# A change to a kernel

A Trainium2 kernel in raw Bass. Each change is traced through the code before it is run; then its result is given, and at the end why.

## The inputs

From the reference program:

~~~python
D_MODEL = 1024
BATCH = 1
SEQ = 512
DEPTH = 2
DEC_BATCH = 8
DEC_SEQ = 8
PAST_LEN = 1024
PAGE_SIZE = 128
N_A_LAYERS = DEPTH // 2
N_B_LAYERS = DEPTH - N_A_LAYERS
D_FF = 2816
CONV_WIDTH = 31
CONV_INNER = D_MODEL
GROUPS = ((128, 1), (512, 4), (2048, 16))
N_GROUPS = 3
HEADS_PER_GROUP = 8
HEAD_DIM = 64
ATTN_WIDTH = HEADS_PER_GROUP * HEAD_DIM
Q_WIDTH = N_GROUPS * ATTN_WIDTH
KV_WIDTH = N_GROUPS * 2 * ATTN_WIDTH
N_BUCKETS = 32
MAX_DISTANCE = 2048
QBLOCK = 128
EPS = 1e-6
NEG_INF = -1e30
kernel_name = "yoco_conformer_dilated_attn_step"
_drawn_inputs = setup_inputs
def setup_inputs(seed: int = 0) -> dict:
    key = jax.random.key(seed)
    ks = jax.random.split(key, 24)
    def nrm(k, shape, scale):
        return jax.random.normal(k, shape, jnp.float32) * scale
    def buf(w):
        return min(w, PAST_LEN)
    kvshape = (2, HEADS_PER_GROUP, HEAD_DIM)
    return {
        "x_prompt": nrm(ks[0], (BATCH, SEQ, D_MODEL), 1.0),
        "x_sample": nrm(ks[1], (DEC_BATCH, DEC_SEQ, D_MODEL), 1.0),
        "state_conv": nrm(ks[2], (N_A_LAYERS, DEC_BATCH, CONV_WIDTH - 1, CONV_INNER), 0.5),
        "cache_kv_w128": nrm(ks[3], (DEC_BATCH, buf(GROUPS[0][0])) + kvshape, 1.0),
        "cache_kv_w512": nrm(ks[4], (DEC_BATCH, buf(GROUPS[1][0])) + kvshape, 1.0),
        "cache_kv_w2048": nrm(ks[5], (DEC_BATCH, buf(GROUPS[2][0])) + kvshape, 1.0),
        "norms": 1.0 + nrm(ks[6], (DEPTH, 3, D_MODEL), 0.02),
        "ffn_w_in": nrm(ks[7], (DEPTH, 2, D_MODEL, 2 * D_FF), D_MODEL ** -0.5),
        "ffn_w_out": nrm(ks[8], (DEPTH, 2, D_FF, D_MODEL), D_FF ** -0.5),
        "conv_w_pw1": nrm(ks[9], (N_A_LAYERS, D_MODEL, 2 * CONV_INNER), D_MODEL ** -0.5),
        "conv_b_pw1": nrm(ks[10], (N_A_LAYERS, 2 * CONV_INNER), 0.02),
        "conv_w_dw": nrm(ks[11], (N_A_LAYERS, CONV_WIDTH, CONV_INNER), CONV_WIDTH ** -0.5),
        "conv_b_dw": nrm(ks[12], (N_A_LAYERS, CONV_INNER), 0.02),
        "conv_ln_g": 1.0 + nrm(ks[13], (N_A_LAYERS, CONV_INNER), 0.02),
        "conv_ln_b": nrm(ks[14], (N_A_LAYERS, CONV_INNER), 0.02),
        "conv_w_pw2": nrm(ks[15], (N_A_LAYERS, CONV_INNER, D_MODEL), CONV_INNER ** -0.5),
        "conv_b_pw2": nrm(ks[16], (N_A_LAYERS, D_MODEL), 0.02),
        "norm_kv": 1.0 + nrm(ks[17], (D_MODEL,), 0.02),
        "w_kv": nrm(ks[18], (D_MODEL, KV_WIDTH), D_MODEL ** -0.5),
        "attn_w_q": nrm(ks[19], (N_B_LAYERS, D_MODEL, Q_WIDTH), D_MODEL ** -0.5),
        "attn_w_o": nrm(ks[20], (N_B_LAYERS, ATTN_WIDTH, D_MODEL), ATTN_WIDTH ** -0.5),
        "rel_bias": nrm(ks[21], (N_BUCKETS, N_GROUPS * HEADS_PER_GROUP), 0.5),
        "norm_final": 1.0 + nrm(ks[22], (D_MODEL,), 0.02),
    }
def setup_inputs(seed=0):
    import zlib
    import numpy as np
    out = dict(_drawn_inputs(seed))
    spreads = {}
    factors = {'conv_ln_g': 4.029,
     'conv_ln_b': 4.637,
     'conv_b_pw2': 2.859,
     'norm_kv': 8.162,
     'norm_final': 8.045}
    for name, (base, spread) in spreads.items():
        noise = np.random.default_rng([zlib.crc32(name.encode()), seed]).standard_normal(out[name].shape)
        drawn = base * np.exp(spread * noise) if base else spread * noise
        out[name] = __import__('jax').numpy.asarray(drawn.astype(out[name].dtype))
    for name, factor in factors.items():
        out[name] = (out[name] * factor).astype(out[name].dtype)
    return out
~~~

## The kernel

This version passes the check below. Parts that the changes do not touch are left out, as marked.

~~~python
import concourse.bass as bass
from concourse import mybir
import numpy as np
f32, f32r = mybir.dt.float32, mybir.dt.float32r
ALU, ACT, AX = mybir.AluOpType, mybir.ActivationFunctionType, mybir.AxisListType
P = 128
D, FF, SEQ, NB, NT = 1024, 2816, 512, 8, 8
SMP = NB * NT
TOK = SEQ + SMP
HALF = TOK // 2
KD, KF = D // P, FF // P
CW = 31
CD = 3
CP = KD - CD
# ... lines 15 to 30 left out
C1, C2, C0, CN = 0, 512, 1024, 1152
SC = CN + 3 * NT
# ... lines 33 to 35 left out
MTILES = dict(pw1=16, pw2=0, kv=0, q=12, wo=0)
CB = {ph: sum(CHUNKS[x] for x in _W_PHASES[:n]) for n, ph in enumerate(_W_PHASES)}
MB = {ph: sum(MTILES[x] for x in _W_PHASES[:n]) for n, ph in enumerate(_W_PHASES)}
NEXT_SIZE = dict.fromkeys(_W_PHASES)
NEXT_SIZE["pw1"] = SIZE["pw2"]
BLK = 4 * P
SEGS, NU = 2, KF // 2
FFN = {f"ffn{n}": n for n in range(4)}
KINDS = (("SA", "SB", "A1", "A2"), ("A1", "A2", "SA", "SB"))
def split_table(g):
    order = [(what, 0) for what in KINDS[g]]
    for u in range(NU):
        if u:
            order.append(("SB", u))
        if u + 1 < NU:
            order += [("A1", 1), ("A2", 1)] if u == 0 else [("A3", u + 1)]
            order.append(("SA", u + 1))
    order += [("out", m) for m in range(KD)]
    return {what: q + 1 for q, what in enumerate(order)}
FIRST = (("P1", "P6", "P5", "P2", "P7", "P4", "P3"), ("P1", "P4", "P2", "P5", "P6", "P7", "P3"))
def product_table(g):
    order = [(x, 0) for x in FIRST[g]]
    for u in range(1, NU):
        order += [(x, u) for x in ("P1", "P2", "P4", "P6", "P7", "P5", "P3")]
    return {what: q + 1 for q, what in enumerate(order)}
def load_table():
    count, place = [0, 0, 0], {}
    for n in range(4):
        for t in range(SEGS * (NU + KD)):
            g, j = divmod(t, NU + KD)
            slot = (t + 2) % 3
            count[slot] += 64 if j < NU else 16
            place[n, g, j] = (slot, count[slot])
    return place
# ... lines 70 to 76 stand in the diff
    return (SEGS * n + g) * len(SPLIT[g]) + SPLIT[g][what, u]
def product_no(n, g, what, u):
    return (SEGS * n + g) * len(PRODUCT[g]) + PRODUCT[g][what, u]
def unit_no(n, g, u):
    return (SEGS * n + g) * NU + u + 1
def out_no(n, g, m):
    return (SEGS * n + g) * KD + m + 1
def term_no(n, p, x):
    base = 3 * (KD // 2) * n
    if n == 2:
        return base + (2 * p + x if x < 3 else KD + p + 1)
    return base + 3 * p + x
def bucket(dist):
    d = np.maximum(dist, 1).astype(np.float32)
    large = 16 + (np.log(d / np.float32(16)) / np.float32(np.log(2048 / 16)) * 16).astype(np.int32)
    return np.where(dist < 16, dist, np.minimum(large, 31))
def bias_onehots():
    one = np.zeros((33, R_LEN), np.float32)
    def put(col, ok, dist):
        one[np.where(ok, bucket(np.where(ok, dist, 0)), 32), col] = 1.0
    y = np.arange(R0_LEN)
    n = SEQ - 1 - y
    put(y, (n >= 0) & (n <= WIN[0]), n)
    y = np.arange(R1_LEN)
    n = P - 1 - y
    put(R0_LEN + y, n >= 0, 4 * n)
    put(R0_LEN + R1_LEN + y, (n >= 0) & (n % 4 == 0), 4 * n)
    hot, bad = np.zeros((2, P, SC), np.float32), np.zeros((NT, SC), np.float32)
    for t in range(NT):
        dist = np.full(SC, -1)
        p = np.arange(CACHE[1])
        dist[C1:C2] = np.where((CACHE[1] + t - p) % DIL[1] == 0, CACHE[1] + t - p, -1)
        m, tt = np.arange(512) // 8, np.arange(512) % 8
        dist[C2:C0] = np.where(tt == t, PAST - 16 * m, -1)
        dist[C0:CN] = CACHE[0] + t - np.arange(P)
        for g in range(3):
            lag = t - np.arange(NT)
            dist[CN + g:SC:3] = np.where((lag >= 0) & (lag % DIL[g] == 0), lag, -1)
        top = np.full(SC, WIN[0])
        top[C1:C2], top[C2:C0] = WIN[1], WIN[2]
        ok = (dist >= 0) & (dist <= top)
        c = np.arange(SC)[ok]
        hot[t // 4, 32 * (t % 4) + bucket(dist[ok]), c] = 1.0
        bad[t, ~ok] = 1.0
    rows = np.zeros((NT, P), np.float32)
    for t in range(NT):
        for j in range(PAIRS):
            rows[t, [32 * j + t, 32 * j + NT + t]] = NEG
# ... lines 125 to 152 left out
    for q, (what, engine) in enumerate(order):
# ... lines 154 to 160 left out
        self.engine, self.sem, self.n, self.i, self.per = engine, sem, 0, None, 0
# ... lines 162 to 164 left out
    def wait(self, back=0):
# ... lines 166 to 172 left out
def trunk_program(nc, I, O):
# ... lines 174 to 248 left out
    UE = 30 + SEQ + NB * (30 + NT)
# ... lines 250 to 264 left out
    Rsb, sbias0 = place("Rsb", [24, R_LEN]), place("sbias0", [P, SC])
# ... lines 266 to 269 left out
    E2 = place("E2", [P, 2, SC])
    e_at.append(at[0])
    Ebad = place("Ebad", [NT, SC])
# ... lines 273 to 276 left out
    relE, relq, selm = place("relE", [33, 24]), place("relq", [P, 24]), place("selm", [NT, P])
    relEh, relEl, relqh, relql, selmh = (place("relEh", [33, 24], f32r), place("relEl", [33, 24], f32r),
                                         place("relqh", [P, 24], f32r), place("relql", [P, 24], f32r),
                                         place("selmh", [NT, P], f32r))
# ... lines 281 to 297 left out
    sPA, sPB, sS, pT, oT = (place("sPA", [P, 2, PW + 1]), place("sPB", [P, 2, PW + 1]), place("sS", [P, SC]),
# ... lines 299 to 302 left out
    sbias, kTs, kT, vinB, bTB = (place("sbias", [P, SC]), place("kTs", [P, PAIRS, SC]), place("kT", [P, 2, 12, P]),
# ... lines 304 to 314 left out
    ps = nc.alloc_psum_tensor("ps", [P, 8, 512], f32)
# ... lines 316 to 331 left out
    sbd = nc.dram_tensor("sbd", (P, SC), f32, kind="Internal").ap()
    kvs = nc.dram_tensor("kvs", (TOK, 6 * AW), f32, kind="Internal").ap()
    kvs3 = kvs.rearrange("t (g x) -> (t g) x", g=3)
    names = """par_in norms_in gain_t gain_ready xa_copied xs_t x_in0 x_in1 bias_in st_in rvec_out sbd_out sbias_in kv_out0 kv_out1 kv_copy cache_copy
        state_copy conv_out y_out w_h w_ready pe_chunk wo_even evac x_ready h_h h_ready
# ... lines 337 to 339 left out
        consts_ready par_t par_ready x_t b_mm b_ev sel_ready glu_done st_t st_ready u_ready u_t u_ev
# ... lines 341 to 344 left out
    S = {n: nc.alloc_semaphore(n) for n in names}
# ... lines 346 to 363 left out
    def parts(what, n, g, u, x):
        r = slot_row(n, g, u)
        if what[0] == "A":
            a, b = {"A1": (0, 1), "A2": (1, 3), "A3": (0, 3)}[what]
            return hlA[:, a:b, x], blk[:, r + a:r + b]
        a = 0 if what == "SA" else 2
# ... lines 370 to 401 left out
    def _(sp):
# ... lines 403 to 414 left out
                         ).then_inc(S["par_in"], 16)
            for row, name in ((B_DW, "conv_b_dw"), (LN_G, "conv_ln_g"), (LN_B, "conv_ln_b"), (B_PW2, "conv_b_pw2")):
                sp.dma_start(parR[row:row + 1, :], I[name]).then_inc(S["par_in"], 16)
            for a, b in ((W_DW, W_DW + 16), (W_DW + 16, NPAR)):
                sp.dma_start(parR[a:b, :], I["conv_w_dw"][0, a - W_DW:b - W_DW]).then_inc(S["par_in"], 16)
        def chunk(ph, i, s, first=False):
            src = chunk_source(sp, ph, i, s)
            if not first:
                sp.wait_ge(S["w_ready"], i * 4 + (CB[ph] + s - 3))
            k, n = src.shape[1], src.shape[2]
            sp.dma_start(wst[:, s, 0:k * n].rearrange("p (k n) -> p k n", n=n), src).then_inc(w_in[s], 16)
        def load(n, g, j):
            slot, _ = LOAD[n, g, j]
            if j < NU:
                w = I["ffn_w_in"][n // 2, n % 2].rearrange("(k e p) n -> p e k n", p=P, e=2)
                raw, c = blk[:, RAW + 4 * slot:RAW + 4 * slot + 4], (NU * g + j) * P
                for up, rows in enumerate((raw[:, 0:3:2], raw[:, 3:0:-2])):
                    for e in range(2):
                        sp.dma_start(rows[:, e].rearrange("p (k n) -> p k n", n=P),
                                     w[:, e, :, c + up * FF:c + up * FF + P]).then_inc(S[f"f_in{slot}"], 16)
            else:
                w = I["ffn_w_out"][n // 2, n % 2].rearrange("(k p) n -> p k n", p=P)
                m = j - NU
                sp.dma_start(raws[:, slot, 0:NU * P].rearrange("p (k n) -> p k n", n=P),
                             w[:, NU * g:NU * (g + 1), m * P:(m + 1) * P]).then_inc(S[f"f_in{slot}"], 16)
        def loads(n):
            for t in range(SEGS * (NU + KD)):
                g, j = divmod(t, NU + KD)
                if t < 3:
                    if n:
                        sp.wait_ge(S["f_ready"], split_no(n - 1, 1, "out", KD - 1))
                        if t:
                            ph = ("", "pw2", "kv", "wo")[n]
                            sp.wait_ge(S["pe_chunk"], CB[ph] + CHUNKS[ph] - 2 + t)
# ... lines 449 to 454 stand in the diff
                    parameters()
        def after_units(n, ph):
            sp.wait_ge(S["f_ready"], split_no(n, 1, "SB", NU - 1))
            for s in range(4):
                if s == 2:
                    sp.wait_ge(S["fo_mm"], out_no(n, 1, KD - 2))
                chunk(ph, 0, s, first=True)
        def stream(ph, start=0):
            n = CHUNKS[ph] // 4
            if n - start == 1:
                for s in range(4):
                    chunk(ph, start, s)
            else:
                with sp.Fori(start, n) as i:
                    for s in range(4):
                        chunk(ph, i, s)
        loads(0)
        after_units(0, "pw1")
        sp.wait_ge(S["fo_mm"], out_no(0, 1, KD - 1))
        sp.dma_start(stR[:], I["state_conv"][0].rearrange("(h b) t n -> (b t) h n", h=2)).then_inc(S["st_in"], 16)
        sp.dma_start(relE[0:32, :], I["rel_bias"]).then_inc(S["rel_in"], 16)
        for q in range(4):
            sp.dma_start(relq[32 * q:32 * q + 32, :], I["rel_bias"]).then_inc(S["rel_in"], 16)
        sp.dma_start(selm[:], I["unseen_rows"]).then_inc(S["rel_in"], 16)
        def spread(ct):
            n = ct - CD
            sp.wait_ge(S["u_ready"], ct + 1)
            if n == 0:
                sp.wait_ge(S["st_ready"], KD)
            if n >= 2:
                sp.wait_ge(S["conv_mm"], n - 1)
            for g in range(2):
                for q in range(NQ):
                    sp.dma_start(uV[32 * q:32 * q + 32, n % 2, g, :], ucat[32 * g:32 * g + 32, ct, q:q + VW]
# ... lines 489 to 512 left out
        sp.wait_ge(S["b_ev"], 6)
# ... lines 514 to 545 left out
        def fresh(dst, b, kv, sem):
            r0 = (SEQ + NT * b) * 3
            sp.dma_start(dst, kvs3[r0:r0 + 24, kv * AW:(kv + 1) * AW]).then_inc(sem, 16)
        def key_rows(b, x):
            if x == 0:
                sp.dma_start(kc[:, 0:4, :], c512[b, :, :, 0, :]).then_inc(S["kc_in0"], 16)
            elif x == 1:
                for k in range(4):
                    sp.dma_start(kc[:, 4 + k, :], c2048[b, k, :, 0:NT, 0, :]).then_inc(S["kc_in1"], 16)
# ... lines 555 to 557 left out
        def value_rows(b, x):
# ... lines 559 to 561 left out
            elif x == 1:
                for k in range(4):
                    sp.dma_start(vc[b % 2][:, 4 + k, :], c2048[b, k, :, 0:NT, 1, :]).then_inc(sem, 16)
# ... lines 565 to 618 left out
        sp.wait_ge(S["conv_out"], 16 * 9)
# ... lines 620 to 628 left out
    def _(pool):
# ... lines 630 to 642 left out
        def shift_cache(g, entries=range(NB), ph=None, start=0, every=0):
            for at_, b in enumerate(entries):
# ... lines 645 to 648 left out
                n = CACHE[g] - NT
                src = I[f"cache_kv_w{WIN[g]}"][b, NT:CACHE[g]].rearrange("t v h d -> t (v h d)")
# ... lines 651 to 656 left out
        pool.dma_start(O["conv_sample"][0, :, 0:CW - 1 - NT], I["state_conv"][0, :, NT:]).then_inc(S["state_copy"], 16)
# ... lines 658 to 673 left out
        for tg in range(2):
            for t4 in range(4):
                t = 4 * tg + t4
                q = slice(32 * t4, 32 * t4 + 32)
                for x, rel in enumerate((relqh, relql)):
                    dst = sel[q, x, tg, :, :].rearrange("p g (j x) -> p g j x", j=PAIRS)[:, :, :, t:t + NT + 1:NT]
# ... lines 680 to 685 left out
        for n in range(CP):
# ... lines 687 to 694 left out
        for b in range(NB):
            if b == 0:
                pool.wait_ge(S["u_ev"], 4)
                pool.dma_start(O["conv_prompt"][0, 0], cst[0:30, 0, :]).then_inc(S["conv_out"], 16)
            pool.dma_start(O["conv_sample"][0, b, CW - 1 - NT:], cst[b * NT:(b + 1) * NT, 1, :]
                           ).then_inc(S["conv_out"], 16)
# ... lines 701 to 711 left out
        for g in range(3):
# ... lines 713 to 716 left out
            pool.dma_start(O[f"kv{g}_sample"][:, CACHE[g] - NT:].rearrange("b t v h d -> b t (v h d)"),
                           kvs[SEQ:TOK, cols].rearrange("(b t) n -> b t n", t=NT)).then_inc(S["kv_copy"], 16)
# ... lines 719 to 729 left out
    def _(act):
# ... lines 731 to 799 left out
        def unit_high(n, g, what, u):
            if u:
                users = {"A1": ("P1",), "A2": ("P2", "P4"), "A3": ("P1", "P2", "P4"), "SA": ("P6", "P7"),
                         "SB": ("P5", "P3")}[what]
# ... lines 804 to 809 left out
            else:
                act.wait_ge(S["sums"], 3 * (unit_no(n, g, u) - 1) + (2 if what == "SA" else 3))
# ... lines 812 to 828 left out
        def units_start(n, g, kinds=None):
            for what in kinds or KINDS[g]:
                unit_high(n, g, what, 0)
        def units(n, g):
# ... lines 833 to 841 left out
            for u in range(NU):
                if u:
                    unit_high(n, g, "SB", u)
# ... lines 845 to 855 left out
                if u == 0:
                    unit_high(n, g, "A1", 1)
                    unit_high(n, g, "A2", 1)
# ... lines 859 to 868 left out
                if u + 1 < NU:
                    unit_high(n, g, "SA", u + 1)
# ... lines 871 to 877 left out
        def outputs(n, g):
# ... lines 879 to 889 left out
                        gain_high(AFTER[n], m)
                        square(AFTER[n], m)
            if g == 0:
                units_start(n, 1)
        def feed_forward(n):
            for g in range(SEGS):
                units(n, g)
                outputs(n, g)
        act.dma_start(parR[NORM:NORM + 6, :], I["norms"].rearrange("a b n -> (a b) n")).then_inc(S["norms_in"], 16)
        def token_sums(*tiles):
            act.wait_ge(S["x_in0"], 32)
            act.wait_ge(S["x_in1"], 32)
            for t in tiles:
                r = P if t < 4 else SMP
                if t:
                    me.wait()
                me.mark(nc.scalar.activation(junk[0:r, :], xr[0:r, t, :], ACT.Square, accum_out=rstdT[0:r, t:t + 1]))
        def terms_high(p):
            for k in range(2):
                term_high(0, p, k)
        def splits_high(p):
            for x in (1, 2, 3):
                term_split_high(0, p, x)
        def x_tile(k):
            act.wait_ge(S["x_t"], k + 1)
            nc.scalar.copy(tokens(xT, k)[:, 0:SEQ], ps[:, X_BANK[k], :]).then_inc(S["xa_copied"], 1)
        act.wait_ge(S["consts_ready"], 1)
        root_table()
        x_tile(0)
        x_tile(1)
        act.wait_ge(S["gain_ready"], 1)
        terms_high(0)
        x_tile(2)
        x_tile(3)
# ... lines 924 to 941 stand in the diff
        std("pw1")
        def conv_out(n):
            act.wait_ge(S["conv_mm"], n + 1)
            o, b = tokens(cT, CD + n), par[:, CD + n:CD + n + 1, B_DW]
            nc.scalar.activation(o[:, 0:SEQ], ps[:, 0, :], ACT.Identity, bias=b)
            nc.scalar.activation(o[:, SEQ:TOK], ps[:, 1, 0:SMP], ACT.Identity, bias=b).then_inc(S["cp_ready"], 1)
        for ct in range(KD):
            for v in range(2):
                c = CB["pw1"] + 2 * ct + v + 2
                if CB["pw1"] + 2 < c < CB["pw1"] + 16:
                    split_high(c, c % 4, SIZE["pw1"])
            if 2 <= ct <= CD:
                t = ct - 1
                act.wait_ge(S["u_ready"], ct)
                nc.scalar.activation(tokens(cT, t)[:, 0:SEQ], ucat[:, t, 0:SEQ], ACT.Identity, scale=column(t, W_DW),
                                     bias=column(t, B_DW))
                nc.scalar.activation(tokens(cT, t)[:, SEQ:TOK].rearrange("p (b t) -> p b t", b=NB),
                                     us[:, t, :, 0:NT], ACT.Identity, scale=column(t, W_DW),
                                     bias=column(t, B_DW)).then_inc(S["tap_first"], 1)
            act.wait_ge(S["evac"], MB["pw1"] + 2 * ct + 6)
            nc.scalar.activation(tb[:], tb[:], ACT.Sigmoid, bias=column(ct, B_PW1 + 1)).then_inc(S["glu_done"], 1)
            if ct == 0:
                act.wait_ge(S["rel_in"], 16 * 6)
                act.wait_ge(S["rel_void"], 1)
                nc.scalar.copy(relEh[:], relE[:]).then_inc(S["bias_h"], 1)
                nc.scalar.copy(relqh[:], relq[:]).then_inc(S["bias_h"], 1)
                nc.scalar.copy(selmh[:], selm[:]).then_inc(S["bias_h"], 1)
            elif ct == KD - 1:
                act.wait_ge(S["u_ready"], KD)
                nc.scalar.copy(un[:].rearrange("p k (b t) -> p k b t", b=NB), us[:, :, :, 30:30 + NT]
                               ).then_inc(S["un_ready"], 1)
                for c in range(CB["pw2"], CB["pw2"] + 2):
                    split_high(c, c % 4, NEXT_SIZE["pw1"])
            if ct > CD:
                conv_out(ct - 1 - CD)
        for n in range(4):
            rows = 30 if n < 2 else SMP
            act.wait_ge(S["u_t"], n + 1)
            nc.scalar.copy(cst[0:rows, n // 2, n % 2 * 512:(n % 2 + 1) * 512], ps[0:rows, 4 + n, :]
# ... lines 981 to 989 stand in the diff
        act.wait_ge(S["b_mm"], 1)
        for n, (a, b) in enumerate(R_PIECE):
            c = n * 512
            nc.scalar.mul(Rsb[:, c:b], ps[0:24, 4 + n, c - a:b - a], -1.0).then_inc(S["b_ev"], 1)
        for k in range(KD):
            act.wait_ge(S["cc_ready"], k + 1)
            if k >= 2:
                act.wait_ge(S["var_mm"], k - 1)
            nc.scalar.activation((ta, tb)[k % 2][:], cT[:, k], ACT.Square).then_inc(S["csq_ready"], 1)
        act.wait_ge(S["var_mm"], KD)
        nc.scalar.activation(rstd4, ps[:, 0, 0:TOK // 4], ACT.Sqrt, scale=1.0 / D, bias=eps[:, 0:1]
                             ).then_inc(S["lnstd_ready"], 1)
        act.wait_ge(S["b_mm"], 2)
        nc.scalar.mul(sbias0[:, C2:C0], ps[:, 1, :], -1.0).then_inc(S["b_ev"], 1)
        for k in range(KD):
            act.wait_ge(S["ln_in"], k + 1)
            me.mark(nc.scalar.activation(cT[:, k], cT[:, k], ACT.Silu, scale=par[:, k:k + 1, LN_G],
                                         bias=par[:, k:k + 1, LN_B]))
            me.wait()
            nc.scalar.copy(cH[:, k], cT[:, k]).then_inc(S["h_h"], 1)
        for m in range(KD):
            c = CB["pw2"] + m + 2
            split_high(c, c % 4, SIZE["pw2"] if m < KD - 2 else NEXT_SIZE["pw2"])
            p, k = divmod(m, 2)
            term_high(1, p, k)
            square("ffn1_in", m)
            for x in ((1,), (2, 3))[k]:
                term_split_high(1, p, x)
            if m == 2:
                act.wait_ge(S["b_mm"], 3)
                nc.scalar.mul(sbias0[:, C1:C2], ps[:, 7, :], -1.0).then_inc(S["b_ev"], 1)
                nc.scalar.mul(sbias0[:, C0:CN], ps[:, 6, 0:P], -1.0)
                for g in range(3):
                    a = P + 3 * NT * g
                    nx = nc.scalar.mul(sbias0[:, CN + g:SC:3], ps[:, 6, a + g:a + 3 * NT:3], -1.0)
                nx.then_inc(S["b_ev"], 1)
            if m == KD - 3:
                act.wait_ge(S["conv_out"], 16 * 9)
                act.wait_ge(S["rvec_out"], 16)
                act.wait_ge(S["sbd_out"], 16)
                units_start(1, 0, ("SA", "SB"))
                act.wait_ge(S["w_ready"], CB["pw2"] + CHUNKS["pw2"])
                units_start(1, 0, ("A1", "A2"))
# ... lines 1033 to 1039 left out
        for n in range(6):
            for s in range(4):
# ... lines 1042 to 1044 left out
                if n == 5 and s == 2:
                    act.wait_ge(S["w_ready"], CB["kv"] + CHUNKS["kv"])
                    units_start(2, 0)
# ... lines 1048 to 1070 left out
        def keys_sample(e, x, j):
            q, _, _ = TURN["ks", e, x, j]
            a, n = ((C1, 512), (C2, 512), (C0, SC - C0))[x]
# ... lines 1074 to 1113 left out
        units_start(3, 0, ("SA", "SB"))
# ... lines 1115 to 1119 left out
        for m in range(KD + 1):
# ... lines 1121 to 1130 left out
            if m == 4:
                act.wait_ge(S["w_ready"], CB["wo"] + CHUNKS["wo"])
                units_start(3, 0, ("A1",))
            elif m == 5:
                units_start(3, 0, ("A2",))
# ... lines 1136 to 1147 left out
    def _(dve):
# ... lines 1149 to 1197 left out
        def unit_low(n, g, what, u):
            dve.wait_ge(S["f_h"], split_no(n, g, what, u))
            o, a = parts(what, n, g, u, 1)
            h, _ = parts(what, n, g, u, 0)
            nc.vector.tensor_tensor(o, a, h.bitcast(f32), ALU.subtract).then_inc(S["f_ready"], 1)
# ... lines 1203 to 1208 left out
            nc.vector.tensor_tensor(o, a, h.bitcast(f32), ALU.subtract).then_inc(S["f_ready"], 1)
        def sums_1_3(n, g, u):
            slot, count = LOAD[n, g, u]
            if u:
                dve.wait_ge(S["f_ready"], split_no(n, g, "SB", u - 1))
            elif g:
                dve.wait_ge(S["f_ready"], split_no(n, 0, "SB", NU - 1))
# ... lines 1216 to 1234 left out
        def units_start(n, g, kinds=None):
            for what in kinds or KINDS[g]:
                unit_low(n, g, what, 0)
        def units(n, g):
            B = P_BANK
            def sums_of_first(u):
                no = unit_no(n, g, u)
                dve.wait_ge(S["f_mm"], max(product_no(n, g, "P2", u), product_no(n, g, "P6", u)))
                dve.wait_ge(S["p1_copied"], no)
                nc.vector.tensor_tensor(cs[:, 1:3], ps[:, B["P6"]:B["P2"] + 1, 0:HALF],
                                        cs[:, 0:1].broadcast_to([P, 2, HALF]), ALU.add).then_inc(S["c11_out"], 1)
# ... lines 1246 to 1251 left out
            def up_sums(u):
                dve.wait_ge(S["f_mm"], product_no(n, g, "P4", u))
                dve.wait_ge(S["u34_out"], unit_no(n, g, u))
                nc.vector.tensor_tensor(tb[:, ::-1], ps[:, B["P5"]:B["P4"] + 1, 0:HALF],
                                        cs[:, 4:5].broadcast_to([P, 2, HALF]), ALU.add).then_inc(S["c22_out"], 1)
            def gate_sum(u):
                no = unit_no(n, g, u)
                dve.wait_ge(S["f_mm"], product_no(n, g, "P3", u))
                dve.wait_ge(S["u34_out"], no)
                nc.vector.tensor_tensor(cs[:, 3], ps[:, B["P3"], 0:HALF], cs[:, 5], ALU.add
                                        ).then_inc(S["c12_out"], 1)
            def gate_scale(u):
                dve.wait_ge(S["c12_out"], unit_no(n, g, u))
                if u == 0 and g == 0:
                    dve.wait_ge(S["std_ready"], ROUND[f"ffn{n}_in"])
                nc.vector.tensor_tensor(ta[:], cs[:, 2:4], rstd[:], ALU.mult).then_inc(S["silu_in"], 1)
            def gated(u):
                dve.wait_ge(S["c22_out"], unit_no(n, g, u))
                dve.wait_ge(S["silu_done"], unit_no(n, g, u))
                nc.vector.tensor_tensor(tb[:], ta[:], tb[:], ALU.mult).then_inc(S["act_in"], 1)
            def act_low(u):
                dve.wait_ge(S["act_h"], unit_no(n, g, u))
                nc.vector.tensor_tensor(actL[:, u], tb[:], actH[:, u].bitcast(f32), ALU.subtract
                                        ).then_inc(S["act_ready"], 1)
            def all_sums(u):
                sums_1_3(n, g, u)
                sum_2(n, g, u)
                sum_4(n, g, u)
            for u in range(NU):
                more = u + 1 < NU
                if u:
                    gate_sum(u - 1)
                    if u == 1 and g == 0:
                        unit_low(n, g, "SB", u)
# ... lines 1286 to 1292 stand in the diff
                    gated(u - 1)
                elif g == 0:
                    if n in ROOT:
                        dve.wait_ge(S["root_done"], ROOT[n])
                        nc.vector.reciprocal(rstdT[:, 0:TT], rstdT[:, 0:TT]).then_inc(S["inv_done"], 1)
                else:
                    unit_low(n, g, "A1", 1)
                if more and not (u == 1 and g == 0):
                    all_sums(u + 1)
                if u:
                    act_low(u - 1)
                if u == 0 and g == 0:
                    unit_low(n, g, "A1", 1)
                    sums_of_first(u)
                    unit_low(n, g, "A2", 1)
                    sums_of_second(u)
                    up_sums(u)
                    unit_low(n, g, "SA", 1)
                elif u == 0:
                    sums_of_first(u)
                    sums_of_second(u)
                    unit_low(n, g, "A2", 1)
                    unit_low(n, g, "SA", 1)
                    up_sums(u)
                else:
                    if u == 1 and g == 0:
                        pass
                    elif more:
# ... lines 1321 to 1332 stand in the diff
            gated(NU - 1)
            act_low(NU - 1)
        def outputs(n, g):
            for m in range(KD):
                if g == 0 and m == KD - 3:
                    units_sums(n, 1)
                if g == 1 and m >= KD - 2 and AFTER[n] != "final":
                    c = m - (KD - 2)
                    split_low(CB[AFTER[n]] + c, c, SIZE[AFTER[n]])
                dve.wait_ge(S["fo_mm"], out_no(n, g, m))
                if m >= 2:
                    dve.wait_ge(S["x_ready"], KD * XV[f"ffn{n}" if g == 0 else AFTER[n]] + m - 1)
                nc.vector.scalar_tensor_tensor(px[m % 2], pair(2 + m % 2), 0.5, rstd[:], ALU.mult, ALU.mult
                                               ).then_inc(S["px_ready"], 1)
                out_low(n, g, m + 2)
                if g == 0 and m == KD - 1:
                    units_start(n, 1, ("SA", "SB"))
                dve.wait_ge(S["px_ready"], out_no(n, g, m))
                nc.vector.tensor_tensor(xT[:, m], xT[:, m], px[m % 2], ALU.add).then_inc(S["x_ready"], 1)
                if g == 1:
                    gain_low(AFTER[n], m)
                elif m == KD - 2:
                    units_start(n, 1, ("A1", "A2"))
        def feed_forward(n):
            for g in range(SEGS):
                units(n, g)
                outputs(n, g)
        nc.vector.memset(void[:], 0.0).then_inc(S["evac"], 4)
        nc.vector.memset(ones[:], 1.0)
        nc.vector.memset(rstdT[:], 1.0)
        nc.vector.memset(eps[:], EPS).then_inc(S["consts_ready"], 1)
        dve.wait_ge(S["gain_t"], 1)
        nc.vector.tensor_copy(par[:, :, NORM:NORM + 6], ps[:, 7, 0:KD * 6].rearrange("p (k n) -> p k n", k=KD)
                              ).then_inc(S["gain_ready"], 1)
        def sample_part(g):
            dve.wait_ge(S["xs_t"], g + 1)
            if g != 2:
                dve.wait_ge(S["xa_copied"], 6 if g == 3 else 2 * g + 2)
            o = xT[:, 2 * g:2 * g + 2].rearrange("p k a b -> p k (a b)")[:, :, SEQ:TOK]
            nc.vector.tensor_copy(o, ps[:, XS_BANK[g], 0:2 * SMP].rearrange("p (k n) -> p k n", k=2)
                                  ).then_inc(S["x_ready"], 2)
        def sums_of(p):
            for k in range(2):
                term_sums(0, p, k)
        def splits_low(p):
            for x in (1, 2, 3):
                term_split_low(0, p, x)
        def x_tiles(g):
            for k in (2 * g, 2 * g + 1):
                dve.wait_ge(S["x_t"], k + 1)
                nc.vector.tensor_copy(tokens(xT, k)[:, 0:SEQ], ps[:, X_BANK[k], :])
            sample_part(g)
        sample_part(0)
        sums_of(0)
        sample_part(1)
# ... lines 1388 to 1400 stand in the diff
        nc.vector.tensor_copy(par[:, :, NORM + 6:], ps[:, 4, 0:KD * NPAR].rearrange("p (k n) -> p k n", k=KD)
                              [:, :, NORM + 6:]).then_inc(S["par_ready"], 1)
        feed_forward(0)
        split_low(CB["pw1"] + 2, 2, SIZE["pw1"])
        invert_std("pw1")
        def prepare():
            nc.vector.memset(ucat[:, :, 0:30], 0.0)
            nc.vector.memset(ucat[:, :, UE:UW], 0.0)
            nc.vector.memset(wR[:, NQ - 1, :, NS - 1:NS], 0.0)
            for q in range(NQ):
                n = len(range(q, CW, NQ))
                nc.vector.tensor_copy(wR[:, q, :, 0:n], par[:, :, W_DW + q:NPAR:NQ])
            nc.vector.reduce_sum(id32[:], ident[:].rearrange("p (q i) -> p i q", q=NQ), AX.X).then_inc(S["wr_ready"], 1)
        def state(half):
            for k in range(4 * half, 4 * half + 4):
                dve.wait_ge(S["st_t"], k // 2 + 1)
                c = k % 2 * 240
                nc.vector.tensor_copy(us[:, k, :, 0:30],
                                      ps[:, k % 4 // 2, c:c + 240].rearrange("p (b t) -> p b t", b=NB)
                                      ).then_inc(S["st_ready"], 1)
        done = [0]
        def taps(n):
            for x in range(done[0], min(done[0] + n, CD * CW)):
                ct, k = divmod(x, CW)
                c, w = tokens(cT, ct), column(ct, W_DW + k)
                u, v = ucat[:, ct, k:k + SEQ], us[:, ct, :, k:k + NT]
                cs = c[:, SEQ:TOK].rearrange("p (b t) -> p b t", b=NB)
                if k == 0 and ct:
                    continue
                if k == 1 and ct:
                    dve.wait_ge(S["tap_first"], ct)
                if k == 0:
                    dve.wait_ge(S["u_ready"], ct + 1)
                    dve.wait_ge(S["st_ready"], KD)
# ... lines 1435 to 1445 left out
        for ct in range(KD):
# ... lines 1447 to 1464 left out
            nc.vector.scalar_tensor_tensor(
                us[:, ct, :, 30:30 + NT], a[:, SEQ:TOK].rearrange("p (b t) -> p b t", b=NB), w,
# ... lines 1467 to 1485 left out
        for m in range(KD):
# ... lines 1487 to 1495 left out
            elif m == KD - 3:
                units_start(1, 0, ("SA", "SB", "A1", "A2"))
        feed_forward(1)
        for n in range(6):
            for s in range(4):
# ... lines 1501 to 1505 left out
                if n == 5 and s == 2:
                    units_start(2, 0)
# ... lines 1508 to 1545 left out
        def queries(e):
            for h2 in range(2):
                q = slice(HD * h2, HD * (h2 + 1))
                nx = nc.vector.tensor_copy(qs[q, :, NT * h2:NT * (h2 + 1)], qTs[q, :, NT * e:NT * (e + 1)])
            nx.then_inc(S["q_ready"], 1)
        def bias_low(i):
# ... lines 1552 to 1560 left out
            else:
                if i == 2:
                    dve.wait_ge(S["sbias_in"], 16)
                nx = nc.vector.tensor_tensor_reduce(
                    sS[:], ps[:, 0:3, :].rearrange("p a b -> p (a b)")[:, 0:SC], sbias[:], 1.0, 3e38, ALU.add, ALU.min,
# ... lines 1566 to 1576 left out
        def sample_out(e):
            dve.wait_ge(S["t_mm"], TURN["o", e][0] + 1)
            o = oT[:].rearrange("p j a b -> p j (a b)")
            for h2 in range(2):
                q = slice(HD * h2, HD * (h2 + 1))
                nx = nc.vector.tensor_copy(
                    o[q, :, SEQ + NT * e:SEQ + NT * (e + 1)],
                    turned(("o", e))[q, 0:P].rearrange("p (j x) -> p j x", j=PAIRS)[:, :, NT * h2:NT * (h2 + 1)])
            nx.then_inc(S["t_dve"], 1)
        def keys_sample(e, x, j):
            a, n = ((C1, 512), (C2, 512), (C0, SC - C0))[x]
# ... lines 1588 to 1631 left out
        for m in range(KD + 2):
# ... lines 1633 to 1643 left out
            if m == 0:
                units_start(3, 0, ("SA", "SB"))
            elif m == 5:
                units_start(3, 0, ("A1",))
            elif m == 6:
                units_start(3, 0, ("A2",))
# ... lines 1650 to 1663 left out
    def _(pe):
# ... lines 1665 to 1746 left out
        def first_unit(n):
            x = KD * XV[f"ffn{n}_in"]
            def part(what, p):
                if p == 0:
                    pe.wait_ge(S["f_ready"], split_no(n, 0, {"P1": "A1", "P2": "A2", "P4": "A2", "P6": "SA", "P7": "SA",
                                                             "P5": "SB", "P3": "SB"}[what], 0))
# ... lines 1753 to 1801 left out
        def units(n, g):
# ... lines 1803 to 1806 left out
            else:
                ready("A1", 0)
                pe.wait_ge(S["px_ready"], out_no(n, 0, KD - 2))
                product("P1")
                ready("A2", 0)
# ... lines 1812 to 1814 left out
                ready("SB", 0)
# ... lines 1816 to 1819 left out
            def cycle(i, u):
# ... lines 1821 to 1823 left out
                pe.wait_ge(S["f_ready"], at(split_no(n, g, "A1" if u == 1 else "A3", u), 3))
                pe.wait_ge(S["p1_copied"], at(before, 1))
                product("P1")
                if u == 1:
# ... lines 1828 to 1831 left out
                    ready("A2", 1)
# ... lines 1833 to 1836 left out
                pe.wait_ge(S["f_ready"], at(split_no(n, g, "SA", u), 3))
                product("P6")
                product("P7")
                pe.wait_ge(S["f_ready"], at(split_no(n, g, "SB", u), 3))
# ... lines 1841 to 1908 left out
        def convolve(n):
# ... lines 1910 to 1921 left out
            for k in range(NS):
                for g in range(4):
                    x = uV[:, s, g, 30 + SEQ:30 + SEQ + NB * (30 + NT) - 2]
                    x = bass.AP(x.tensor, x.offset + 4 * k, [list(x.ap[0]), [30 + NT, NB], [1, NT]])
# ... lines 1926 to 1962 left out
                mean_of((c - 3) // 2 - 1)
        pe.wait_ge(S["evac"], MB["pw1"] + 16 + 4)
        pe.wait_ge(S["un_ready"], 1)
        for n in range(4):
            for k in range(4):
                kk = n % 2 * 4 + k
                if n < 2:
                    nx = nc.tensor.transpose(ps[0:30, 4 + n, k * P:(k + 1) * P], ucat[:, kk, SEQ:SEQ + 30], ident[:])
                else:
                    nx = nc.tensor.transpose(ps[0:SMP, 4 + n, k * P:(k + 1) * P], un[:, kk], ident[:])
            nx.then_inc(S["u_t"], 1)
        mean_of(KD - 2)
        for k in range(CD - 1):
            mean_of(k)
        convolve(CP - 1)
        def prompt_bias(n):
            a, b = R_PIECE[n]
            nc.tensor.matmul(ps[0:24, 4 + n, 0:b - a], relEh[:], E1r[:, a:b], start=True, stop=False)
            return nc.tensor.matmul(ps[0:24, 4 + n, 0:b - a], relEl[:], E1r[:, a:b], start=False, stop=True)
        def sample_bias(out, a, b, g):
            for tg in range(2):
                for x in range(2):
                    nc.tensor.matmul(out, sel[:, x, tg, g, :], E2r[:, tg, a:b],
                                     start=tg == 0 and x == 0, stop=False)
            if a == C1:
                pe.wait_ge(S["bias_h"], 6)
            return nc.tensor.matmul(out, selmh[:], Ebadr[:, a:b], start=False, stop=True)
        pe.wait_ge(S["u_ev"], 4)
        pe.wait_ge(S["bias_h"], 4)
        pe.wait_ge(S["rel_low"], 1)
        for n in range(3):
            nx = prompt_bias(n)
        nx.then_inc(S["b_mm"], 1)
        mean_of(KD - 1)
# ... lines 1997 to 2003 stand in the diff
            for q in range(4):
                a = q * (TOK // 4)
                nx = nc.tensor.matmul(ps[32 * q:32 * q + 32, 0, 0:TOK // 4], ones[:, 0:32],
# ... lines 2007 to 2022 stand in the diff
        def pw2_part(m, k):
            nx = split_mm(halves(PW2_PAIR[m]), wH[:, m % 2, k * P:(k + 1) * P], wL[:, m % 2, k * P:(k + 1) * P],
                          cH[:, k], cL[:, k], k == 0, k == KD - 1)
            if k == KD - 1:
                nx.then_inc(S["pe_chunk"], 1)
        pe.wait_ge(S["b_ev"], 4)
        for k in range(KD + 3):
            if k < KD:
                if k == 0:
                    pe.wait_ge(S["w_ready"], CB["pw2"] + 1)
                pe.wait_ge(S["h_ready"], HB["pw2"] + k + 1)
                pw2_part(0, k)
            if k >= 3:
                if k == 3:
                    pe.wait_ge(S["w_ready"], CB["pw2"] + 2)
                pw2_part(1, k - 3)
        for m in range(2, KD):
            pe.wait_ge(S["w_ready"], CB["pw2"] + m + 1)
            pe.wait_ge(S["x_ready"], KD * XV["ffn1_in"] + m - 1)
            if m == 2:
                pe.wait_ge(S["ln_in"], KD)
            for k in range(KD):
                pw2_part(m, k)
        feed_forward(1)
        pe.wait_ge(S["px_ready"], out_no(1, 1, KD - 2))
        hHf, hLf = hH[:].rearrange("p k a b -> p k (a b)"), hL[:].rearrange("p k a b -> p k (a b)")
        def kv_columns(n, first):
            for s in range(4):
                pe.wait_ge(S["w_ready"], n * 4 + (CB["kv"] + s + 1))
                if first:
                    pe.wait_ge(S["h_ready"], HB["kv"] + 2 * s + 2)
                for t in range(TT):
                    if s == 0 and not first:
                        pe.wait_ge(S["kv_evac"], n * 5 + (t + 1))
# ... lines 2057 to 2105 left out
        def scores(i):
# ... lines 2107 to 2124 left out
            else:
# ... lines 2126 to 2129 left out
                for bank, g, a, b, c, step in (
                        (0, 1, C1, C2, 0, 1), (1, 2, C2, C0, 0, 1), (2, 0, C0, CN, 0, 1),
                        (2, 0, CN, SC, P, 3), (2, 1, CN + 1, SC, P + 1, 3), (2, 2, CN + 2, SC, P + 2, 3)):
# ... lines 2133 to 2254 left out
_OUTS = (("y_prompt", (1, SEQ, D)), ("y_sample", (NB, NT, D)), ("conv_prompt", (1, 1, CW - 1, D)),
# ... lines 2256 to 2271 left out
~~~

## The check

Each version is built for the chip and then run in the instruction-level simulator with its race detector on. The run must end, and the outputs must be finite and agree with the reference within bounds. A version can fail by a data race, a semaphore race, a deadlock, NaN or inf, wrong values, a read of memory that it has not written, or a refusal by the build. The simulator fills memory that was never written with NaN and refuses most reads of bytes that still belong to an earlier tile.

## Change 1, to the kernel above

~~~diff
--- before.py
+++ after.py
@@ -70,7 +70,7 @@
 SPLIT, PRODUCT, LOAD = [split_table(g) for g in range(SEGS)], [product_table(g) for g in range(SEGS)], load_table()
 def a_split(u, what):
     return "A3" if u > 1 else what
-FIRST_SPLITS = ("A1", "SA", "A2", "SB")
+FIRST_SPLITS = ("A1", "A2", "SA", "SB")
 def split_no(n, g, what, u):
     if n == g == u == 0 and what in FIRST_SPLITS:
         return FIRST_SPLITS.index(what) + 1
@@ -449,6 +449,8 @@
                 else:
                     g3, j3 = divmod(t - 3, NU + KD)
                     what = (a_split(j3, "A2"), j3) if j3 < NU else ("out", j3 - NU)
+                    if t == 3 and n == 0:
+                        what = ("SA", 0)
                     sp.wait_ge(S["f_ready"], split_no(n, g3, *what))
                 load(n, g, j)
                 if n == 0 and t == 1:
@@ -924,18 +926,18 @@
         splits_high(0)
         x_tile(6)
         x_tile(7)
-        units_start(0, 0, ("A1",))
+        units_start(0, 0, ("A1", "A2"))
         terms_high(1)
-        token_sums(0, 1)
-        units_start(0, 0, ("SA",))
+        units_start(0, 0, ("SA", "SB"))
+        token_sums(0)
         splits_high(1)
-        units_start(0, 0, ("A2", "SB"))
         terms_high(2)
+        token_sums(1)
         splits_high(2)
         terms_high(3)
-        token_sums(2, 3)
+        token_sums(2)
         splits_high(3)
-        token_sums(4)
+        token_sums(3, 4)
         feed_forward(0)
         act.wait_ge(S["par_ready"], 1)
         split_high(CB["pw1"] + 2, 2, SIZE["pw1"])
@@ -981,9 +983,9 @@
                            ).then_inc(S["u_ev"], 1)
         act.wait_ge(S["hot_in"], 16)
         nc.scalar.copy(E1r[:], E1[:]).then_inc(S["bias_h"], 1)
+        conv_out(CP - 1)
         act.wait_ge(S["bias_in"], 16 * 2)
         nc.scalar.copy(E2r[:].rearrange("p a b -> p (a b)"), E2[:].rearrange("p a b -> p (a b)")).then_inc(S["bias_h"], 1)
-        conv_out(CP - 1)
         nc.scalar.copy(Ebadr[:], Ebad[:]).then_inc(S["bias_h"], 1)
         root_table()
         act.wait_ge(S["c_ready"], CD)
@@ -1286,7 +1288,6 @@
                         gate_scale(u - 1)
                         all_sums(u + 1)
                         unit_low(n, g, "A3", u + 1)
-                        sums_of_first(u)
                     else:
                         gate_scale(u - 1)
                         unit_low(n, g, "SB", u)
@@ -1321,12 +1322,13 @@
                         unit_low(n, g, "A3", u + 1)
                     else:
                         out_low(n, g, 0)
-                    if u > 1 or g:
-                        sums_of_first(u)
-                    if more:
+                    sums_of_first(u)
+                    if more and (u > 1 or g):
                         unit_low(n, g, "SA", u + 1)
                     sums_of_second(u)
                     up_sums(u)
+                    if u == 1 and g == 0:
+                        unit_low(n, g, "SA", u + 1)
             gate_sum(NU - 1)
             gate_scale(NU - 1)
             out_low(n, g, 1)
@@ -1388,13 +1390,10 @@
         x_tiles(2)
         splits_low(0)
         sample_part(3)
-        units_start(0, 0, ("A1",))
+        units_start(0, 0, ("A1", "A2"))
         units_sums(0, 0)
-        sums_of(1)
-        units_start(0, 0, ("SA",))
-        splits_low(1)
-        units_start(0, 0, ("A2", "SB"))
-        for p in (2, 3):
+        units_start(0, 0, ("SA", "SB"))
+        for p in (1, 2, 3):
             sums_of(p)
             splits_low(p)
         dve.wait_ge(S["par_t"], 1)
@@ -1997,7 +1996,6 @@
         pe.wait_ge(S["bias_h"], 5)
         pe.wait_ge(S["sel_ready"], 1)
         sample_bias(ps[:, 7, :], C1, C2, 1)
-        sample_bias(ps[:, 1, :], C2, C0, 2).then_inc(S["b_mm"], 1)
         mean_of(CD - 1)
         for k in range(KD):
             pe.wait_ge(S["csq_ready"], k + 1)
@@ -2007,16 +2005,16 @@
                                       tokens((ta, tb)[k % 2])[:, a:a + TOK // 4], start=k == 0, stop=k == KD - 1,
                                       tile_position=(0, 32 * q))
             nx.then_inc(S["var_mm"], 1)
-        pe.wait_ge(S["b_ev"], 3)
-        sample_bias(ps[:, 6, 0:P], C0, CN, 0)
-        sample_bias(ps[:, 6, P:P + 3 * NT], CN, SC, 0)
+        sample_bias(ps[:, 1, :], C2, C0, 2).then_inc(S["b_mm"], 1)
         pe.wait_ge(S["lninv_ready"], 1)
         for q in range(4):
             a = q % 2 * (TOK // 4)
             nx = nc.tensor.matmul(ps[:, 2 + q // 2, a:a + TOK // 4],
                                   ident[:, 32 * q:32 * q + 1].broadcast_to([P, P]), rstd4, start=True, stop=True)
         nx.then_inc(S["ln_bc"], 1)
-        for g in range(1, 3):
+        pe.wait_ge(S["b_ev"], 3)
+        sample_bias(ps[:, 6, 0:P], C0, CN, 0)
+        for g in range(3):
             a = P + 3 * NT * g
             nx = sample_bias(ps[:, 6, a:a + 3 * NT], CN, SC, g)
         nx.then_inc(S["b_mm"], 1)
~~~

### Trace

1. The diff, hunk by hunk.
- `FIRST_SPLITS` becomes A1, A2, SA, SB. It sets the `f_h`/`f_ready` numbers of n=g=u=0.
- `loads`: at t=3, n=0 the `f_ready` wait targets SA instead of A2.
- ACT prologue: the four splits, `terms_high`, `splits_high` and `token_sums` are reordered (`rstdT`, `junk`, `me`).
- ACT: `conv_out(CP - 1)` moves above the E2r copy (banks 0 and 1, `cp_ready`, `bias_h`).
- DVE `units`: at u=1, g=0, `sums_of_first(1)` moves after `gated(0)` and `act_low(0)`, and the SA 2 low moves after `up_sums(1)` (`cs`, `tb`, `c11_out`, `c22_out`, `f_ready`).
- DVE prologue: the splits follow the new order, and `sums_of(1)` comes after all four.
- PE: `sample_bias(ps[:, 1, :])` moves after the variance loop. The bank 6 pieces and the wait `b_ev` 3 move after `ln_bc`.

2. Numbering. `split_no(0,0,what,0)` now gives A1=1, A2=2, SA=3, SB=4. ACT runs `("A1", "A2")` and then `("SA", "SB")`, and DVE runs the same two calls. `unit_low` waits `f_h >= split_no(...)`, so the low of A2 waits 2 and meets the high of A2, and SA waits 3 and meets SA. PE's `first_unit` takes its numbers from the same function: P1 waits 1, P2 and P4 wait 2, P6 and P7 wait 3, P5 and P3 wait 4. Producers and consumers agree.

3. Load t=3. `load_table` gives t=0 slot 2 and t=3 slot (3+2)%3=2, so the DMA overwrites unit 0's raw rows. The old target A2 would now mean `f_ready` 2, which DVE reaches before `units_sums(0, 0)` has read those rows. Does the new target cover the sums? SA is 3. Its low is issued after A1, A2 and all three sums on DVE, whose queue is strict FIFO by the Trainium skill's TensorE page. It also waits `f_h` 3, which follows ACT's A1 and A2 highs. Before the change, number 3 was A2's low, likewise issued after the sums and behind an ACT wait of `sums` 2. The cover is therefore the same: later units also put `all_sums(u + 1)` ahead of the A3 low that releases the slot. SB reads sum rows, not raw ones, as its wait on `sums` shows. The t=4 load waits A2 of unit 1, with the usual number.

4. Prologue cycle. ACT order: A1, A2, terms 1, SA (`sums` 2), SB (`sums` 3), token 0, splits 1. DVE order: A1, A2, three sums, SA, SB, `sums_of(1)`, `splits_low(1)`. DVE's sums do not need ACT's SA, so the sums arrive. Could `terms_high(1)` wait on something DVE now issues only after SA, such as `sums_of(1)`? The body of `term_high` is left out. The names and the pw2 loop, where `term_high` precedes `term_split_high`, make the high an input of the sums. For p=0, ACT runs `terms_high(0)` early, while DVE runs `sums_of(0)` right after `sample_part(0)`. No printed wait goes the other way. `splits_high(1)` waits on sums that DVE reaches after SB's low, whose high ACT has already issued. No printed cycle exists.

5. Token sums. The tiles run 0, 1, 2, 3, 4 as before, and `if t: me.wait()` still separates successive `junk` writes even with other instructions between. All are issued before `feed_forward(0)`, where the root is taken. `xr` is read later for tile 3 only, relative to `splits_high(3)`; tile 4 was already read after it. Whether `xr` or `junk` shares bytes with split buffers lies in left-out placement lines.

6. DVE at u=1, g=0, new order: `gate_sum(0)`, SB 1, `gate_scale(0)`, `all_sums(2)`, A3 2, `gated(0)`, `act_low(0)`, `sums_of_first(1)`, `sums_of_second(1)`, `up_sums(1)`, SA 2. The table wants SB 1, A3 2, SA 2 and next SB 2; the next loop trip issues SB 2 after SA 2, so the count order holds. `if more and (u > 1 or g)` and the tail `if` are exclusive, so SA 2 is issued exactly once. For u=2, `sums_of_first` runs once and SA 3 follows as before. At u=10 (NU=11) `more` is false, and only the sums run.

7. Does delaying `sums_of_first(1)` deadlock? `gated(0)` needs `silu_done` 1 and `c22_out` 1, and `act_low(0)` needs `act_h` 1. If ACT waited for `c11_out` of unit 1 before giving `act_h` of unit 0, there would be a cycle. For u=2 and for g=1, u=1, DVE already runs gated, act_low and then `sums_of_first`. The printed ACT loop special-cases only u=0 and u+1<NU. The order is therefore already exercised; ACT's middle lines are left out.

8. SA 2 late. `up_sums(1)` waits P4 and `u34_out`; neither takes SA 2 in the printed lines. PE's u=1 cycle wants A1, A2, SA and SB of unit 1, all issued earlier. At u=0 the same pattern, `up_sums(0)` and then SA 1, is in use. For buffers, `sums_of_first(1)` writes `cs[:, 1:3]` after `gate_scale(0)` has read `cs[:, 2:4]`, and `up_sums(1)` writes `tb` after `gated(0)` and `act_low(0)`. Both stay in order. The sum rows that SA 2 reads are rewritten only by `all_sums(3)`, in the following trip.

9. `conv_out(CP - 1)` waits `conv_mm` 5. PE issues `convolve(CP - 1)` before any `b_mm` work, so nothing blocks it. It reads banks 0 and 1 earlier than before. PE writes bank 1 only after `bias_h` 5, which ACT now raises after `conv_out`, an order at least as strong. PE's prompt bias needs `bias_h` 4, already given by three rel copies and E1r.

10. PE bias order. `sample_bias(ps[:, 7, :])` still does the `bias_h` 6 wait before any other sample bias. Bank 0 takes the variance, then bank 1 takes C2:C0 and raises `b_mm` to 2. ACT waits `var_mm`, takes the Sqrt from bank 0, then waits `b_mm` 2; PE raises that before its `lninv_ready` wait, so no cycle forms. ACT reading bank 0 beside PE writing bank 1 involves different banks.

11. Bank 6. `ln_bc` writes banks 2 and 3, behind `lninv_ready` as before. The moved `b_ev` 3 wait guards bank 6, which held Rsb's third piece, and still precedes its first new write. For g=0, a=P and `ps[:, 6, a:a+24]` equals the removed call. Starts at disjoint columns on finished groups clear only bits, as the Trainium skill's PSUM page says. `b_mm` reaches 3 after the last piece. PW2 still waits `b_ev` 4, given after bank 1 is copied.

12. E2r, sel and Ebadr are read later for the C2 and C0 columns. The last reader before `b_mm` 3 already read CN:SC of both halves after `ln_bc`. Only a partial overlap with something written in between could hurt, and its placement is left out.

13. Weighing. The riskiest new access is the t=3 load over unit 0's raw rows, closed by the target `("SA", 0)` at number 3. Residual doubt rests on hidden aliasing and ACT's unseen middle lines. The forecast is a pass.

Verdict before the run: it passes the check (chance of passing: 88 in 100).

### Result

The version passed the check.

## Why change 1 passed

A near version failed with a data race:

~~~text
RaceCondition: Single-core race (core 0)
WRITE(blk_52) without proper synchronization with prior op READ(blk_52) which is DVE instruction #21, but this WRITE is only synchronized with DVE instructions through #20. The current op is SDMA packets on HWDGE queue of SP (qSPDynamicHW) engines 0,1,2,3,4,5,6,7,8,9,10,11,12,13,14,15 (#25 on engine 0).
Prior Instruction I-4271 : DVE TensorTensor wait:S[f_in2]>=64 out=[dt.float32@blk_52_set+512:[[11264, 128], [1, 1024]]] in=[dt.float32@blk_52_set+10752:[[11264, 128], [0, 2], [1, 512]], dt.float32@blk_52_set+9216:[[11264, 128], [1, 1024]]] op=AluOpType.subtract  update:S[sums]++1
[cut]
~~~

From that version to this one:

~~~diff
--- before.py
+++ after.py
@@ -450,4 +450,6 @@
                     g3, j3 = divmod(t - 3, NU + KD)
                     what = (a_split(j3, "A2"), j3) if j3 < NU else ("out", j3 - NU)
+                    if t == 3 and n == 0:
+                        what = ("SA", 0)
                     sp.wait_ge(S["f_ready"], split_no(n, g3, *what))
                 load(n, g, j)
~~~

The fragile place is the load at `t == 3`. `load_table` gives t=0 and t=3 the same slot, (3+2)%3 = 2, so this DMA overwrites unit 0's raw rows. The new `FIRST_SPLITS` makes A2 number 2, and DVE issues `units_start(0, 0, ("A1", "A2"))` before `units_sums(0, 0)`. `a_split(0, "A2")` is A2, so the unpatched wait is `f_ready` 2, which is met before the sums have read the slot.

The near version shows this. The prior read is DVE #21, `wait:S[f_in2]>=64`, `update:S[sums]++1`, a sum over `blk_52`; the SP write "is only synchronized with DVE instructions through #20". That #20 is A2's low is likely; the message does not name it.

`what = ("SA", 0)` raises the wait to 3. SA's low comes after all three sums in DVE's queue, which the Trainium skill calls strict FIFO, and its `f_h` wait stands behind ACT's wait of `sums` 2. In the kernel before the change, A2 was itself number 3 and was issued after the sums, so the old target protected the slot.

Deciding rule, from the code and the message: the wait that frees a slot must cover the slot's last reader on every engine, for instance by counting the increment of that reader itself or of a compute instruction issued after it on the same engine.

The trace in hindsight. The forecast was right. Step 3 decided it: it predicted that the old target "would now mean `f_ready` 2", reached before `units_sums(0, 0)`, and closed it with SA at number 3.

Step 6 is false in one clause: at u=10 "only the sums run". `out_low(n, g, 0)` also runs there, before `sums_of_first(u)`.

Steps 4, 5, 7 and 12 rested on left-out lines: the term bodies, buffer placement and ACT's middle lines. The pass settles their doubts for the simulator: no deadlock and no race by hidden aliasing was reported. It shows nothing about the chip.

To carry over. When producers counted by one shared semaphore are reordered, recheck every wait that uses a count to free a buffer: it must still cover the buffer's last reader on every engine, for instance by naming the increment of that reader itself or of a compute instruction issued after it on the same engine, even though all producer and consumer numbers agree.
